# A change to a kernel

A Trainium2 kernel in Tile for eight cores. Each change is traced through the code before it is run; then its result is given, and at the end why.

## The inputs

From the reference program:

~~~python
D_MODEL = 1024
BATCH = 1
SEQ = 256
DEPTH = 2
N_MIXERS = 2
N_SSD_LAYERS = (DEPTH + 1) // 2
N_SC_LAYERS = DEPTH // 2
RMS_EPS = 1e-5
D_FF = 2816
SSD_EXPAND = 2
SSD_D_INNER = SSD_EXPAND * D_MODEL
SSD_HEAD_DIM = 64
SSD_N_HEADS = SSD_D_INNER // SSD_HEAD_DIM
SSD_N_GROUPS = 4
SSD_HEADS_PER_GROUP = SSD_N_HEADS // SSD_N_GROUPS
SSD_D_STATE = 128
SSD_CONV_W = 4
SSD_CHUNK = 128
SSD_CONV_DIM = SSD_D_INNER + 2 * SSD_N_GROUPS * SSD_D_STATE
SSD_IN_DIM = SSD_D_INNER + SSD_CONV_DIM + SSD_N_HEADS
SSD_DT_MIN = 1e-3
SSD_DT_MAX = 1e-1
SC_CONV_W = 3
kernel_name = "hybrid_ssd_shortconv_macaron"
_drawn_inputs = setup_float32
def setup_float32(seed: int = 0) -> dict:
    key = jax.random.key(0)
    ks = jax.random.split(key, 20)
    f32 = jnp.float32
    nrm = lambda k, shape, fan_in: jax.random.normal(k, shape, f32) * (fan_in ** -0.5)
    x = jax.random.normal(ks[0], (BATCH, SEQ, D_MODEL), f32)
    norm_w = 1.0 + 0.01 * jax.random.normal(ks[1], (DEPTH, 3, D_MODEL), f32)
    ffn_w_gate = nrm(ks[2], (DEPTH, 2, D_MODEL, D_FF), D_MODEL)
    ffn_w_up = nrm(ks[3], (DEPTH, 2, D_MODEL, D_FF), D_MODEL)
    ffn_w_down = nrm(ks[4], (DEPTH, 2, D_FF, D_MODEL), D_FF)
    ssd_w_in = nrm(ks[5], (N_SSD_LAYERS, D_MODEL, SSD_IN_DIM), D_MODEL)
    ssd_conv_w = nrm(ks[6], (N_SSD_LAYERS, SSD_CONV_W, SSD_CONV_DIM), SSD_CONV_W)
    ssd_conv_b = 0.01 * jax.random.normal(ks[7], (N_SSD_LAYERS, SSD_CONV_DIM), f32)
    dt0 = jnp.exp(jax.random.uniform(ks[8], (N_SSD_LAYERS, SSD_N_HEADS), f32)
                  * (math.log(SSD_DT_MAX) - math.log(SSD_DT_MIN)) + math.log(SSD_DT_MIN))
    ssd_dt_bias = dt0 + jnp.log(-jnp.expm1(-dt0))
    ssd_a_log = jnp.log(jax.random.uniform(ks[9], (N_SSD_LAYERS, SSD_N_HEADS), f32, 1.0, 16.0))
    ssd_d = 1.0 + 0.1 * jax.random.normal(ks[10], (N_SSD_LAYERS, SSD_N_HEADS), f32)
    ssd_norm_w = 1.0 + 0.01 * jax.random.normal(ks[11], (N_SSD_LAYERS, SSD_D_INNER), f32)
    ssd_w_out = nrm(ks[12], (N_SSD_LAYERS, SSD_D_INNER, D_MODEL), SSD_D_INNER)
    sc_w_in = nrm(ks[13], (N_SC_LAYERS, D_MODEL, 3 * D_MODEL), D_MODEL)
    sc_conv_w = nrm(ks[14], (N_SC_LAYERS, SC_CONV_W, D_MODEL), SC_CONV_W)
    sc_w_out = nrm(ks[15], (N_SC_LAYERS, D_MODEL, D_MODEL), D_MODEL)
    final_norm_w = 1.0 + 0.01 * jax.random.normal(ks[16], (D_MODEL,), f32)
    return {"x": x, "norm_w": norm_w, "ffn_w_gate": ffn_w_gate, "ffn_w_up": ffn_w_up,
            "ffn_w_down": ffn_w_down, "ssd_w_in": ssd_w_in, "ssd_conv_w": ssd_conv_w,
            "ssd_conv_b": ssd_conv_b, "ssd_dt_bias": ssd_dt_bias, "ssd_a_log": ssd_a_log,
            "ssd_d": ssd_d, "ssd_norm_w": ssd_norm_w, "ssd_w_out": ssd_w_out,
            "sc_w_in": sc_w_in, "sc_conv_w": sc_conv_w, "sc_w_out": sc_w_out,
            "final_norm_w": final_norm_w}
def setup_float32(seed=0):
    import zlib
    import numpy as np
    out = dict(_drawn_inputs(seed))
    spreads = {}
    factors = {'norm_w': 2.96,
     'ssd_conv_b': 4.222,
     'ssd_norm_w': 21.238,
     'final_norm_w': 32.724,
     'ssd_d': 8.0}
    for name, (base, spread) in spreads.items():
        noise = np.random.default_rng([zlib.crc32(name.encode()), seed]).standard_normal(out[name].shape)
        drawn = base * np.exp(spread * noise) if base else spread * noise
        out[name] = __import__('jax').numpy.asarray(drawn.astype(out[name].dtype))
    for name, factor in factors.items():
        out[name] = (out[name] * factor).astype(out[name].dtype)
    return out
def setup_inputs():
    return {k: jnp.asarray(v).astype(jnp.bfloat16) for k, v in setup_float32(0).items()}
~~~

## The kernel

This version passes the check below. Parts that the changes do not touch are left out, as marked.

~~~python
from concourse import mybir
import concourse.bass as bass
BF = mybir.dt.bfloat16
F32 = mybir.dt.float32
ALU = mybir.AluOpType
ACTF = mybir.ActivationFunctionType
ET = mybir.EngineType
D = 1024
FL = 352
EPS = 1e-5
SHARD = ("core_a", "core_b", "hbm")
def input_shard_spec():
    return {
# ... lines 14 to 17 left out
        "ssd_norm_w": (None, SHARD),
# ... lines 19 to 21 left out
        "sc_conv_w": (None, None, SHARD),
        "sc_w_out": (None, SHARD, None),
    }
def kernel(tc, ins, outs):
# ... lines 26 to 32 left out
    ):
        K = Kern(tc, nc, ins, outs, wp, cp, xp, sp, pp)
        K.build()
class Kern:
# ... lines 37 to 45 stand in the diff
        wp, cp = self.wp, self.cp
        self.wf = {}
        for i in range(4):
            self.wf[i] = (wp.tile([128, 8 * FL + 32], BF, name=f"wg{i}"), wp.tile([128, 8 * FL + 32], BF, name=f"wu{i}"),
                          wp.tile([128, 3, D], BF, name=f"wd{i}"))
        self.w_dt = wp.tile([128, 8, 4], BF, name="w_dt")
        self.w_xi = wp.tile([128, 8, 512], BF, name="w_xi")
# ... lines 53 to 57 left out
        self.stage2 = cp.tile([21, 128], BF, name="stage2")
# ... lines 59 to 61 left out
        self.xs = {(h, j): cp.tile([128, D], BF, name=f"xs{h}{j}") for h in range(2) for j in range(2)}
        self.xs_n = {0: 0, 1: 0}
    def ffn_pieces(self, i):
        ins, S = self.ins, self.nc.sync
        a, b = i // 2, i % 2
        g, u, d = self.wf[i]
        gs = ins["ffn_w_gate"][a, b].rearrange("(k p) f -> p k f", p=128)
        us = ins["ffn_w_up"][a, b].rearrange("(k p) f -> p k f", p=128)
        ds_ = ins["ffn_w_down"][a, b]
# ... lines 71 to 78 left out
    def loads_early(self):
        nc, ins, xp = self.nc, self.ins, self.xp
        V = nc.vector
        x = ins["x"]
        self.xin = {h: xp.tile([128, D], BF, name=f"x0_{h}") for h in range(2)}
        nc.sync.dma_start(out=self.xin[0][:], in_=x[0, 0:128, :])
        nc.scalar.dma_start(out=self.stage[:], in_=ins["norm_w"].rearrange("a b (k p) -> (a b k) p", p=128))
        f0 = self.ffn_pieces(0)
        for p in f0[0:2]:
            p()
        nc.sync.dma_start(out=self.xin[1][:], in_=x[0, 128:256, :])
# ... lines 90 to 96 stand in the diff
        V.memset(self.brow[:], 0.0)
        for h in range(2):
# ... lines 99 to 111 stand in the diff
        pid, S = self.pid_sp, nc.sync
        win = ins["ssd_w_in"][0].rearrange("(k p) f -> p k f", p=128)
        gsp = (pid // 2) * 128
        S.dma_start(out=self.w_dt[:], in_=win[:, :, bass.ds(pid * 4 + 5120, 4)])
        S.dma_start(out=self.w_xi[:, :, 256:384], in_=win[:, :, bass.ds(gsp + 4096, 128)])
        S.dma_start(out=self.w_xi[:, :, 384:512], in_=win[:, :, bass.ds(gsp + 4608, 128)])
        cb = ins["ssd_conv_b"]
        for j, n in enumerate(("ssd_dt_bias", "ssd_a_log", "ssd_d")):
            S.dma_start(out=self.h4[:, j, :], in_=ins[n][0:1, :].to_broadcast([128, 4]))
        S.dma_start(out=self.brow[0:1, 0:256], in_=cb[:, bass.ds(pid * 256, 256)])
        S.dma_start(out=self.brow[0:1, 256:384], in_=cb[:, bass.ds(gsp + 2048, 128)])
        S.dma_start(out=self.brow[0:1, 384:512], in_=cb[:, bass.ds(gsp + 2560, 128)])
        scw = ins["sc_w_in"][0].rearrange("(k p) f -> p k f", p=128)
        f1, f2, f3 = self.ffn_pieces(1), self.ffn_pieces(2), self.ffn_pieces(3)
        sc = [lambda j=j: S.dma_start(out=self.w_sc[:, :, j * 128:(j + 1) * 128],
                                      in_=scw[:, :, bass.ds(pid * 128 + j * 1024, 128)]) for j in range(3)]
        self.queue = {
            ("send", 0, 0): [lambda: S.dma_start(out=self.w_xi[:, :, 0:256], in_=win[:, :, bass.ds(pid * 256 + 2048, 256)])],
            ("gath", 0, 0): [lambda: S.dma_start(out=self.w_z[:], in_=win[:, :, bass.ds(pid * 256, 256)])],
            ("send", 0, 1): [lambda: S.dma_start(out=self.w_so[:], in_=ins["ssd_w_out"][0].rearrange("(m p) f -> p m f", p=128))],
# ... lines 132 to 139 left out
            ("gath", 2, 1): [lambda: S.dma_start(out=self.w_sco[:], in_=ins["sc_w_out"][0])],
            ("send", 3, 0): f3[0:2],
            ("gath", 3, 0): f3[2:3],
            ("send", 3, 1): f3[3:4] + f3[5:6],
# ... lines 144 to 149 stand in the diff
    def consts_early(self):
        nc, cp = self.nc, self.cp
        V, P = nc.vector, nc.gpsimd
        identf = cp.tile([128, 128], F32, name="identf")
        P.memset(identf[:], 0.0)
        P.affine_select(out=identf[:], in_=identf[:], compare_op=ALU.not_equal, fill=1.0,
# ... lines 156 to 162 left out
        self.ident = cp.tile([128, 128], BF, name="ident")
        self.ident32 = cp.tile([128, 128], F32, name="ident32")
        self.identf = identf
    def consts_ident(self):
        V = self.nc.vector
        V.tensor_copy(self.ident[:], self.identf[:])
        V.tensor_scalar(self.ident32[:], self.identf[:], 32.0, None, ALU.mult)
    def consts_mid(self):
        nc, cp = self.nc, self.cp
        V, P = nc.vector, nc.gpsimd
        self.sel1 = cp.tile([128, 128], BF, name="sel1")
        self.selh = cp.tile([128, 128], BF, name="selh")
        self.selr = cp.tile([128, 128], BF, name="selr")
        for t in (self.sel1, self.selh, self.selr):
            V.memset(t[:], 0.0)
        with nc.allow_low_precision("one-hot sum"):
            V.tensor_reduce(out=self.sel1[:, 0:16], in_=self.ident.rearrange("p (r t) -> p t r", t=16),
                            axis=mybir.AxisListType.X, op=ALU.add)
        V.tensor_scalar(self.selh[:, 0:16], self.sel1[:, 0:16], 0.5, None, ALU.mult)
        V.tensor_copy(self.selr[:, 0:16], self.ident[:, 0:16])
        self.triu = cp.tile([128, 128], F32, name="triu")
        P.memset(self.triu[:], 1.0)
        P.affine_select(out=self.triu[:], in_=self.triu[:], compare_op=ALU.is_ge, fill=0.0,
                        base=0, pattern=[[1, 128]], channel_multiplier=-1)
        self.mneg = cp.tile([128, 128], BF, name="mneg")
        P.memset(self.mneg[:], 0.0)
        P.affine_select(out=self.mneg[:], in_=self.mneg[:], compare_op=ALU.is_ge, fill=-1e30,
# ... lines 190 to 192 left out
        P.memset(self.xpad[:], 0.0)
        P.memset(self.xapad[:], 0.0)
    def consts_norm(self):
        nc, cp = self.nc, self.cp
        ps = self.pp.tile([128, 48], BF, name="msc", tag="R1")
        nc.tensor.transpose(ps[:], self.stage[:], self.ident[0:48, 0:48])
# ... lines 199 to 201 left out
    def consts_cols(self):
        nc, cp = self.nc, self.cp
        V = nc.vector
        ps = self.pp.tile([128, 22], BF, name="msc2", tag="R1")
        nc.tensor.transpose(ps[:, 0:21], self.stage2[:], self.ident[0:21, 0:21])
        self.cols2 = cp.tile([128, 24], F32, name="cols2")
        V.tensor_copy(self.cols2[:, 0:21], ps[:, 0:21])
# ... lines 209 to 220 stand in the diff
        self.h4f = cp.tile([128, 3, 4], F32, name="h4f")
        V.tensor_copy(self.h4f[:], self.h4[:])
        self.dh = cp.tile([128, 4], F32, name="dh")
# ... lines 224 to 228 left out
        self.na = cp.tile([128, 4], F32, name="na")
        A.activation(self.na[:], self.h4f[:, 1, :], ACTF.Exp)
# ... lines 231 to 233 left out
        for e in range(2):
            V.tensor_tensor(out=pb[:, :, e, :], in0=idv[:, :, 0, :], in1=idv[:, :, 1, :], op=ALU.add)
        self.triub = cp.tile([128, 128], BF, name="triub")
        V.tensor_copy(self.triub[:], self.triu[:])
    def consts_late(self):
        for k in range(3):
            self.nc.vector.tensor_scalar(self.cds[:, k, :], self.ident[:], self.cols2[:, 16 + k:17 + k], None, ALU.mult)
    def scale_wso(self, m, eng):
        w, c = self.w_so[:, m, :], self.cols2[:, 19 + m:20 + m]
        if eng == "A":
            self.nc.scalar.activation(w, w, ACTF.Copy, scale=c)
        else:
            self.nc.vector.tensor_scalar(w, w, c, None, ALU.mult)
    def warm(self, n, tag):
        T = self.nc.tensor
        ps = self.pp.tile([128, 128], F32, name="warm", tag=tag)
        for _ in range(n):
            T.matmul(ps[:], self.ones_b[:], self.ones_b[:], start=True, stop=True)
    def T(self, h, i):
        self.T_sq(h, i)
        self.T_pe(h, i)
        self.T_ev(h, i)
    def T_sq(self, h, i):
        if i > 0:
            self.cc.wait_inc(*self.pend_x.pop(h), acquire=[self.xin[h][:]])
        self.sq_act(h)
        self.sq_inv(h)
    def sq_act(self, h):
        nc, sp = self.nc, self.sp
# ... lines 263 to 265 left out
    def sq_inv(self, h):
        nc, sp = self.nc, self.sp
        iv = sp.tile([128, 1], F32, name="inv", tag=f"inv{h}")
        st = sp.tile([128, 1], F32, name="sst", tag=f"sst{h}")
# ... lines 270 to 272 left out
    def T_pe(self, h, i):
        nc, sp, pp = self.nc, self.sp, self.pp
        xin = self.xin[h]
        pz = pp.tile([128, 2, 128], BF, name="xTz_ps", tag="R0")
        p0 = pp.tile([128, 4, 128], BF, name="xT0_ps", tag="xt0")
        p1 = pp.tile([128, 2, 128], BF, name="xT1_ps", tag="xt1")
        for k in range(8):
            out = pz[:, k, :] if k < 2 else p0[:, k - 2, :] if k < 6 else p1[:, k - 6, :]
            nc.tensor.transpose(out, xin[:, k * 128:(k + 1) * 128], self.ident[:])
        self.tp[h] = (pz, p0, p1)
    def T_ev(self, h, i):
        nc, sp, pp = self.nc, self.sp, self.pp
        xin = self.xin[h]
        pz, p0, p1 = self.tp[h]
        xT = sp.tile([128, 8, 128], BF, name="xT", tag=f"xT{h}")
        for k in (0, 2, 4):
            src = pz[:] if k == 0 else p0[:, k - 2:k, :]
            nc.vector.tensor_tensor(out=xT[:, k:k + 2, :], in0=src,
                                    in1=self.nw[:, i, k:k + 2].unsqueeze(2).to_broadcast([128, 2, 128]), op=ALU.mult)
        for k in (6, 7):
            nc.scalar.activation(xT[:, k, :], p1[:, k - 6, :], ACTF.Copy, scale=self.nw[:, i, k:k + 1])
        self.xT[h] = xT
    def IB(self, h):
        self.IB_dg(h)
        self.IB_mm(h)
    def IB_dg(self, h):
        self.dg = self.sp.tile([128, 128], F32, name="dg", tag="dg")
        self.nc.vector.tensor_scalar(self.dg[:], self.ident32[:], self.inv[h][:], None, ALU.mult)
    def IB_mm(self, h):
        nc, sp, pp = self.nc, self.sp, self.pp
        ib = pp.tile([128, 128], F32, name="ib", tag="xt1")
        nc.tensor.matmul(ib[:], self.ones32[:], self.dg[:], start=True, stop=True)
        ibs = sp.tile([128, 128], F32, name="ibs", tag=f"ibs{h}")
        nc.scalar.copy(ibs[:], ib[:])
        self.ib[h] = ibs
    KO = tuple(range(8))
    def proj(self, out, w, c0, xT):
        for j, k in enumerate(self.KO):
            self.nc.tensor.matmul(out, w[:, k, c0:c0 + 128], xT[:, k, :], start=j == 0, stop=j == 7)
    def fproj(self, out, w, c0, xT):
        for j, k in enumerate(self.KO):
            self.nc.tensor.matmul(out, w[:, k * FL + c0:k * FL + c0 + 128], xT[:, k, :], start=j == 0, stop=j == 7)
# ... lines 315 to 325 stand in the diff
        gs = sp.tile([128, 3, 128], F32, name="gs", tag="gs")
        nc.vector.tensor_tensor(out=gs[:], in0=self.gp[:], in1=self.ib[h].unsqueeze(1).to_broadcast([128, 3, 128]), op=ALU.mult)
        sg = sp.tile([128, 3, 128], F32, name="sg", tag="sg")
        nc.scalar.activation(sg[:], gs[:], ACTF.Silu)
        self.sg[h] = sg
    def upp(self, h, f):
        nc, sp, pp = self.nc, self.sp, self.pp
        u = self.wf[f][1]
        u01 = pp.tile([128, 2, 128], F32, name="u01", tag="Y")
        u2 = pp.tile([128, 128], F32, name="u2", tag="D1")
        for m in range(2):
            self.fproj(u01[:, m, :], u, m * 128, self.xT[h])
        self.fproj(u2[:], u, 256, self.xT[h])
# ... lines 339 to 345 stand in the diff
    def down(self, h, f, step):
        aT, wd = self.aT[h], self.wf[f][2]
        self.out_mm([(aT[:, 0, :], wd[:, 0, :]), (aT[:, 1, :], wd[:, 1, :]), (aT[0:96, 2, :], wd[0:96, 2, :])])
    def outproj(self, h, step, pairs, extra=None):
        self.out_mm(pairs)
        self.out_ev(h, step, extra)
    def out_mm(self, pairs):
        nc, pp = self.nc, self.pp
        n = len(pairs)
        self.dp = [pp.tile([128, 512], F32, name=f"dp{j}", tag=f"D{j}") for j in range(2)]
        for j in range(2):
            for q, (a, wt) in enumerate(pairs):
                nc.tensor.matmul(self.dp[j][:], a, wt[:, j * 512:(j + 1) * 512], start=q == 0, stop=q == n - 1)
    def out_ev(self, h, step, extra=None):
# ... lines 360 to 367 stand in the diff
            nc.vector.tensor_tensor(out=pay[:, D + 1:D + 2], in0=ex, in1=pay[:, D:D + 1], op=ALU.subtract)
        rv = self.rbuf[step, h]
        s = self.sems.pop()
        inc = self.cc.remote_dma_broadcast_einops(rv[:], pay, remote_sem=s, rearrange="R (S t) f -> S (R t) f")
        self.pend_r[h] = (s, inc)
        self.release(("send", step, h), last)
    def gnorm(self, h):
        nc, sp, pp = self.nc, self.sp, self.pp
        rv = self.rbuf[1, h]
        self.cc.wait_inc(*self.pend_r.pop(h), acquire=[rv[:]])
        pr = pp.tile([128, 1], F32, name="pr", tag="xt1")
        for e in range(2):
            nc.tensor.matmul(pr[:], self.pairm[:], rv[:, D + e:D + e + 1], start=e == 0, stop=e == 1)
        st = sp.tile([128, 1], F32, name="gst", tag="gst")
        nc.vector.tensor_scalar(st[:], pr[:], float(512 * EPS), 1.0 / 512, ALU.add, ALU.mult)
        iv = sp.tile([128, 1], F32, name="giv", tag="giv")
        nc.gpsimd.tensor_tensor(out=iv[:], in0=st[:], in1=self.mhalf[:], op=ALU.pow)
        self.giv = iv
    def gsel(self):
        nc, sp, iv = self.nc, self.sp, self.giv
        self.sels = sp.tile([128, 128], BF, name="sels", tag="sels")
        nc.vector.tensor_scalar(self.sels[:], self.sel1[:], iv[:], None, ALU.mult)
# ... lines 390 to 416 stand in the diff
        self.pend_x[h] = (s, inc)
        self.xin[h] = xb
# ... lines 419 to 426 stand in the diff
            for m in range(2):
# ... lines 428 to 454 stand in the diff
        V.scalar_tensor_tensor(out=dt[:], in0=self.dvv[:], scalar=0.0, in1=l1[:], op0=ALU.max, op1=ALU.add)
        ac = sp.tile([128, 4], F32, name="ac", tag="ac")
        V.scalar_tensor_tensor(out=ac[:], in0=dt[:], scalar=-1.0, in1=self.na[:], op0=ALU.mult, op1=ALU.mult)
        ah = sp.tile([128, 2, 4], BF, name="ah", tag=f"ah{h}")
        V.tensor_copy(ah[:, 0, :], ac[:])
        V.tensor_tensor(out=self.up[:, 2:4, lo:lo + 128], in0=self.xb[:], in1=ibb, op=ALU.mult)
        V.tensor_tensor(out=ah[:, 1, :], in0=ac[:], in1=ah[:, 0, :], op=ALU.subtract)
        hd = sp.tile([128, 4], F32, name="hd", tag=f"hd{h}")
        V.tensor_scalar(hd[:], dt[:], 0.5, None, ALU.mult)
        V.tensor_tensor(out=self.up[:, 0:2, lo:lo + 128], in0=xx[:], in1=ibb, op=ALU.mult)
        self.hd[h], self.ah[h] = hd, ah
    def ssd2a(self, h):
        nc, sp, pp = self.nc, self.sp, self.pp
        V, A, T = nc.vector, nc.scalar, nc.tensor
        ah = self.ah[h]
        cs = pp.tile([128, 4], F32, name="cs", tag="xt1")
        for e in range(2):
            T.matmul(cs[:], self.triub[:], ah[:, e, :], start=e == 0, stop=e == 1)
        ab = pp.tile([128, 4, 128], F32, name="ab", tag="R1" if h else "D0")
        for q in range(4):
            for e in range(2):
                T.matmul(ab[:, q, :], ah[:, e, q:q + 1].to_broadcast([128, 128]), self.triub[:],
# ... lines 477 to 479 left out
        if h == 1:
            self.E = sp.tile([128, 4, 128], BF, name="E", tag="E")
            A.activation(self.E[:], ab[:], ACTF.Exp)
        else:
            self.de = sp.tile([128, 4], F32, name="de", tag="de")
            V.tensor_tensor(out=self.de[:], in0=ab[:, :, 127], in1=self.nacs[:], op=ALU.add)
        self.abp = ab
    def ssd2b(self, h):
        nc, sp, pp = self.nc, self.sp, self.pp
        V, A, T = nc.vector, nc.scalar, nc.tensor
        o = h * 128
        ab, nacs = self.abp, self.nacs
        bc = pp.tile([128, 2, 128], F32, name="bcp", tag="X")
# ... lines 493 to 497 left out
        xc = pp.tile([128, 256], F32, name="xc", tag="Y")
        for c in range(2):
            for k in range(4):
                T.matmul(xc[:, c * 128:(c + 1) * 128], self.up[:, c, o + k:o + k + 128], self.cdx[:, k, c, :],
                         start=(c == 0 and k == 0), stop=False, skip_group_check=True)
        T.matmul(xc[:], self.ones_b[:], self.brow[:, 0:256], start=False, stop=True, skip_group_check=True)
        L = sp.tile([128, 4, 128], BF, name="L", tag="L")
        bt = sp.tile([128, 2, 128], F32, name="bt", tag="bt")
        xt = sp.tile([128, 256], F32, name="xt", tag="xt")
        A.activation(bt[:], bc[:], ACTF.Tanh, scale=0.5)
        for q in range(2):
            A.activation(L[:, q, :], ab[:, q, :], ACTF.Exp, bias=nacs[:, q:q + 1])
        if h == 0:
            self.B2 = self.cp.tile([128, 2, 2, 128], BF, name="B2")
        V.scalar_tensor_tensor(out=self.B2[:, h], in0=bt[:], scalar=1.0, in1=bc[:], op0=ALU.add, op1=ALU.mult)
        A.activation(xt[:], xc[:], ACTF.Tanh, scale=0.5)
        for q in range(2, 4):
            A.activation(L[:, q, :], ab[:, q, :], ACTF.Exp, bias=nacs[:, q:q + 1])
        if h == 0:
            self.dec = sp.tile([128, 4], F32, name="dec", tag="dec")
            A.activation(self.dec[:], self.de[:], ACTF.Exp)
        x2 = sp.tile([128, 4, 64], F32, name="x2", tag="x2")
        V.scalar_tensor_tensor(out=x2.rearrange("p a b -> p (a b)"), in0=xt[:], scalar=1.0, in1=xc[:], op0=ALU.add, op1=ALU.mult)
        self.Lm, self.x2 = L, x2
    def ssd3(self, h):
        nc, sp, pp = self.nc, self.sp, self.pp
        V, A, T = nc.vector, nc.scalar, nc.tensor
        xT, ib, L, x2, hd = self.xT[h], self.ib[h], self.Lm, self.x2, self.hd[h]
        nb = 1 + h
        cbp = pp.tile([128, nb, 128], F32, name="cbp", tag="X")
        zp = pp.tile([128, 2, 128], F32, name="zp", tag="R0")
        self.proj(zp[:, 0, :], self.w_z, 0, xT)
        for b in range(nb):
            T.matmul(cbp[:, b, :], self.B2[:, b, 0, :], self.B2[:, h, 1, :], start=True, stop=True)
        self.proj(zp[:, 1, :], self.w_z, 128, xT)
        cb = sp.tile([128, nb, 128], BF, name="cb", tag=f"cb{h}")
        A.activation(cb[:], cbp[:], ACTF.Copy, scale=0.25)
# ... lines 535 to 556 stand in the diff
        xD, M = self.xD, self.M
        yp = pp.tile([128, 2, 128], F32, name="yp", tag="Y")
        for p in range(2):
            T.matmul(yp[:, p, :], xD[:, 2 * p:2 * p + 2, :].rearrange("p a b -> p (a b)"), self.ident[:], start=True, stop=False)
            for e in range(2):
                if h == 1:
                    T.matmul(yp[:, p, :], self.xapad[:, p, e, :], self.Mo[:, 2 * p + e, :], start=False, stop=False)
                T.matmul(yp[:, p, :], self.xpad[:, h, p, e, :], M[:, 2 * p + e, :], start=False, stop=e == 1)
        z2 = sp.tile([128, 2, 128], F32, name="z2", tag="z2")
        V.scalar_tensor_tensor(out=z2[:], in0=self.zt[:], scalar=1.0, in1=self.zs[:], op0=ALU.add, op1=ALU.mult)
        gT = sp.tile([128, 2, 128], BF, name="gT", tag=f"gT{h}")
        V.scalar_tensor_tensor(out=gT[:], in0=yp[:], scalar=0.5, in1=z2[:], op0=ALU.mult, op1=ALU.mult)
        gq = sp.tile([128, 2, 128], BF, name="gq", tag=f"gq{h}")
        V.tensor_tensor(out=gq[:], in0=gT[:], in1=gT[:], op=ALU.mult)
        self.gT[h], self.gq[h] = gT, gq
    def xap(self):
        for e in range(2):
            self.nc.vector.tensor_tensor(out=self.xapad[:, :, e, e * 64:e * 64 + 64], in0=self.xpad[:, 0, :, e, e * 64:e * 64 + 64],
                                         in1=self.dec[:, e::2].unsqueeze(2).to_broadcast([128, 2, 64]), op=ALU.mult)
    def ssd5(self, h):
# ... lines 577 to 583 stand in the diff
        self.outproj(h, 1, [(gT[:, p, :], self.w_so[:, p, :]) for p in range(2)], extra=rowsq)
    def SC_a(self, h):
# ... lines 586 to 597 stand in the diff
        V.tensor_tensor(out=t1[:], in0=self.sc12[:], in1=ib.unsqueeze(1).to_broadcast([128, 2, 128]), op=ALU.mult)
        V.tensor_tensor(out=self.cup[:, 2 + h * 128:2 + h * 128 + 128], in0=t1[:, 0, :], in1=t1[:, 1, :], op=ALU.mult)
        self.bg = sp.tile([128, 128], F32, name="sct0", tag="sct0")
        V.tensor_tensor(out=self.bg[:], in0=self.sc0[:], in1=ib[:], op=ALU.mult)
    def SC_b(self, h, o, i):
        nc, sp, pp = self.nc, self.sp, self.pp
        c0 = h * 128
        vp = pp.tile([128, 128], F32, name="vp", tag="X")
        for k in range(3):
            nc.tensor.matmul(vp[:], self.cds[:, k, :], self.cup[:, c0 + k:c0 + k + 128], start=k == 0, stop=k == 2)
# ... lines 608 to 614 stand in the diff
        xin = self.xin[h]
        C = 576
        self.cc.wait_inc(*self.pend_x.pop(h), acquire=[xin[:]])
        s1 = sp.tile([128, 1], F32, name="ss1", tag=f"ss1{h}")
        s2 = sp.tile([128, 1], F32, name="ss2", tag=f"ss2{h}")
        j1 = sp.tile([128, D], BF, name="j1", tag="j1")
        nc.scalar.activation(j1[:, 0:C], xin[:, 0:C], ACTF.Square, accum_out=s1[:])
        V.scalar_tensor_tensor(out=j1[:, C:], in0=xin[:, C:], scalar=1.0, in1=xin[:, C:],
                               op0=ALU.mult, op1=ALU.mult, accum_out=s2[:])
        xl = sp.tile([128, 8, 128], BF, name="xl", tag="xT0").rearrange("p a b -> p (a b)").bitcast(F32)
        xr = sp.tile([128, 8, 128], BF, name="xr", tag="xT1").rearrange("p a b -> p (a b)").bitcast(F32)
        P.tensor_tensor(out=xr[:, 0:384], in0=xin[:, 640:1024], in1=self.fw[:, 640:1024], op=ALU.mult)
        st = sp.tile([128, 1], F32, name="sst", tag=f"sst{h}")
        V.tensor_scalar(st[:], s1[:], s2[:], float(D * EPS), ALU.add, ALU.add)
        iv = sp.tile([128, 1], F32, name="inv", tag=f"inv{h}")
        P.tensor_tensor(out=iv[:], in0=st[:], in1=self.mhalf[:], op=ALU.pow)
        V.tensor_tensor(out=xl, in0=xin[:, 0:512], in1=self.fw[:, 0:512], op=ALU.mult)
        V.tensor_tensor(out=xr[:, 384:512], in0=xin[:, 512:640], in1=self.fw[:, 512:640], op=ALU.mult)
        y = sp.tile([128, D + 2], BF, name="yo", tag=f"pay{h}")[:, 0:D]
        V.tensor_scalar(y[:, 0:512], xl, iv[:], None, ALU.mult)
        nc.scalar.activation(y[:, 640:1024], xr[:, 0:384], ACTF.Copy, scale=iv[:])
# ... lines 636 to 647 stand in the diff
        for st in range(6):
            for h in range(2):
                w = D + (2 if st == 1 else 0)
                self.rbuf[st, h] = xp.tile([128, w], BF, name=f"rb{st}{h}")
                self.gbuf[st, h] = xp.tile([128, D], BF, name=f"gb{st}{h}")
                shared += [self.rbuf[st, h][:], self.gbuf[st, h][:]]
# ... lines 654 to 659 left out
    def program(self):
        nc = self.nc
        A = nc.scalar
        self.consts_early()
        self.loads_early()
        A.preload_act_table_set("silu_and_others")
# ... lines 666 to 762 stand in the diff
~~~

## The check

Each version is built for the chip and then run in the instruction-level simulator with its race detector on. The run must end, and the outputs must be finite and agree with the reference within bounds. A version can fail by a data race, a semaphore race, a deadlock, NaN or inf, wrong values, a read of memory that it has not written, or a refusal by the build. The simulator fills memory that was never written with NaN and refuses most reads of bytes that still belong to an earlier tile. Tile gives a tile its slot at its first write; tiles of one tag take their slots in the order in which the code first writes them, while other ready work may be reordered; a deadlock over slots is found when the kernel is built. The race detector takes semaphore waits and drains, with what follows from them, as order. Queue order serves between TensorE's matmuls and transposes, except in the row-tile case below; on another engine it does not order a compute instruction's write after an earlier compute instruction's read, whatever the distance. It also counts as data races, when nothing orders them, two engines on one PSUM bank and 32-partition quadrant, reads included; two matmuls from different row tiles of one tiling mode into one bank and quadrant; and two Pool instructions in which different Q7 cores both read or both write the same 16 partitions, the cores being counted from each operand's start partition. A wait on an engine's compute instruction covers its earlier compute instructions. Most reads of SBUF or PSUM bytes last written under another tensor's name are refused, padding included.

## Change 1, to the kernel above

~~~diff
--- before.py
+++ after.py
@@ -37,9 +37,9 @@
     def __init__(self, tc, nc, ins, outs, wp, cp, xp, sp, pp):
         self.tc, self.nc, self.ins, self.outs = tc, nc, ins, outs
         self.wp, self.cp, self.xp, self.sp, self.pp = wp, cp, xp, sp, pp
-    def after(self, inst, anchor):
-        if anchor is not None:
-            self.tc.add_manual_dep(inst.ins, anchor.ins.name,
+    def after(self, inst, anchors):
+        for a in anchors:
+            self.tc.add_manual_dep(inst.ins, a.ins.name,
                                    mybir.DependencyInfo(mybir.DependencyClass.Sync, mybir.DependencyReason.SCHED_ONLY),
                                    reason="keep the DMA queues free for the exchanges")
     def alloc(self):
@@ -90,7 +90,7 @@
         for p in f0[2:]:
             p()
         self.pid_sp = nc.sync.partition_id()
-        pid_pl = nc.gpsimd.partition_id()
+        self.pid_pl = pid_pl = nc.gpsimd.partition_id()
         for h in range(2):
             V.memset(self.xs[h, 0][:], 0.0)
         self.consts_ident()
@@ -99,13 +99,6 @@
             V.memset(self.xs[h, 1][:], 0.0)
         for h in range(2):
             nc.gpsimd.dma_start(out=self.xs[h, 0][0:16, :], in_=x[0, bass.ds(pid_pl * 16 + h * 128, 16), :])
-        gpl = (pid_pl // 2) * 128
-        cw, st, P = ins["ssd_conv_w"][0], self.stage2, nc.gpsimd
-        P.dma_start(out=st[0:8, :], in_=cw[:, bass.ds(pid_pl * 256, 256)].rearrange("k (c p) -> k c p", p=128))
-        P.dma_start(out=st[8:12, :], in_=cw[:, bass.ds(gpl + 2048, 128)])
-        P.dma_start(out=st[12:16, :], in_=cw[:, bass.ds(gpl + 2560, 128)])
-        P.dma_start(out=st[16:19, :], in_=ins["sc_conv_w"][0])
-        P.dma_start(out=st[19:21, :], in_=ins["ssd_norm_w"].rearrange("a (m p) -> (a m) p", p=128))
         for g, u, _ in self.wf.values():
             V.memset(g[:, 8 * FL:], 0.0)
             V.memset(u[:, 8 * FL:], 0.0)
@@ -144,6 +137,14 @@
             ("gath", 3, 1): f3[4:5],
             ("send", 4, 0): [lambda: S.dma_start(out=self.fw[:], in_=ins["final_norm_w"][:].unsqueeze(0).to_broadcast([128, D]))],
         }
+    def loads_rows(self):
+        gpl = (self.pid_pl // 2) * 128
+        cw, st, P = self.ins["ssd_conv_w"][0], self.stage2, self.nc.gpsimd
+        P.dma_start(out=st[0:8, :], in_=cw[:, bass.ds(self.pid_pl * 256, 256)].rearrange("k (c p) -> k c p", p=128))
+        P.dma_start(out=st[8:12, :], in_=cw[:, bass.ds(gpl + 2048, 128)])
+        P.dma_start(out=st[12:16, :], in_=cw[:, bass.ds(gpl + 2560, 128)])
+        P.dma_start(out=st[16:19, :], in_=self.ins["sc_conv_w"][0])
+        P.dma_start(out=st[19:21, :], in_=self.ins["ssd_norm_w"].rearrange("a (m p) -> (a m) p", p=128))
     def release(self, key, anchor):
         for p in self.queue.pop(key, []):
             self.after(p(), anchor)
@@ -209,12 +210,15 @@
         self.cdx = cp.tile([128, 4, 2, 128], BF, name="cdx")
         self.cdb = cp.tile([128, 4, 2, 128], BF, name="cdb")
         self.cds = cp.tile([128, 3, 128], BF, name="cds")
-    def consts_diag(self):
+    def consts_diag(self, part):
         V, A = self.nc.vector, self.nc.scalar
-        for k in range(4):
+        for k in range(2 * part, 2 * part + 2):
             for c in range(2):
-                V.tensor_scalar(self.cdb[:, k, c, :], self.ident[:], self.cols2[:, 8 + 4 * c + k:9 + 4 * c + k], None, ALU.mult)
                 A.activation(self.cdx[:, k, c, :], self.ident[:], ACTF.Copy, scale=self.cols2[:, k * 2 + c:k * 2 + c + 1])
+        if part == 0:
+            for k in range(4):
+                for c in range(2):
+                    V.tensor_scalar(self.cdb[:, k, c, :], self.ident[:], self.cols2[:, 8 + 4 * c + k:9 + 4 * c + k], None, ALU.mult)
     def consts_ssd(self):
         nc, cp = self.nc, self.cp
         V, A = nc.vector, nc.scalar
@@ -315,11 +319,13 @@
     def gate(self, h, f):
         gp = self.pp.tile([128, 3, 128], F32, name="gp", tag="X")
         g = self.wf[f][0]
+        self.IB_dg(h)
         for k in range(8):
+            if k == 6:
+                self.IB_mm(h)
             for m in range(3):
                 self.nc.tensor.matmul(gp[:, m, :], g[:, k * FL + m * 128:k * FL + m * 128 + 128], self.xT[h][:, k, :],
                                       start=k == 0 and m == 0, stop=k == 7, skip_group_check=True)
-        self.IB(h)
         self.gp = gp
     def silu(self, h):
         nc, sp = self.nc, self.sp
@@ -339,7 +345,8 @@
         si = sp.tile([128, 3, 128], F32, name="si", tag="si")
         aT = sp.tile([128, 3, 128], BF, name="aT", tag=f"aT{h}")
         V = nc.vector
-        V.tensor_tensor(out=si[:], in0=self.sg[h][:], in1=self.ib[h].unsqueeze(1).to_broadcast([128, 3, 128]), op=ALU.mult)
+        V.tensor_tensor(out=si[:, 0:2, :], in0=self.sg[h][:, 0:2, :], in1=self.ib[h].unsqueeze(1).to_broadcast([128, 2, 128]), op=ALU.mult)
+        V.tensor_tensor(out=si[:, 2, :], in0=self.sg[h][:, 2, :], in1=self.ib[h][:], op=ALU.mult)
         V.tensor_tensor(out=aT[:, 0:2, :], in0=u01[:], in1=si[:, 0:2, :], op=ALU.mult)
         V.tensor_tensor(out=aT[:, 2, :], in0=u2[:], in1=si[:, 2, :], op=ALU.mult)
         self.aT[h] = aT
@@ -360,8 +367,8 @@
         nc, sp = self.nc, self.sp
         w = D + (2 if extra is not None else 0)
         pay = sp.tile([128, D + 2], BF, name="pay", tag=f"pay{h}")[:, 0:w]
-        nc.vector.tensor_copy(pay[:, 0:512], self.dp[0][:])
-        last = nc.scalar.copy(pay[:, 512:1024], self.dp[1][:])
+        last = [nc.vector.tensor_copy(pay[:, 0:512], self.dp[0][:]),
+                nc.scalar.copy(pay[:, 512:1024], self.dp[1][:])]
         if extra is not None:
             ex = extra()
             nc.vector.tensor_copy(pay[:, D:D + 1], ex)
@@ -390,27 +397,39 @@
     def red(self, h, step):
         self.red_mm(h, step)
         self.red_ev(h, step)
-    def red_mm(self, h, step):
+    def red_pre(self, h, full=False):
+        nc, pp = self.nc, self.pp
+        xo = self.xs[h, self.xs_n[h]]
+        rp1 = pp.tile([128, 512], F32, name="rp1", tag="R1")
+        nc.tensor.matmul(rp1[:], self.selr[:], xo[:, 512:1024], start=True, stop=False)
+        self.pre[h] = rp1
+    def red_mm(self, h, step, act=False):
         nc, pp = self.nc, self.pp
         rv = self.rbuf[step, h]
-        xo = self.xs[h, self.xs_n[h]]
         sel = self.sel1 if step == 4 else self.selh
-        rp = [pp.tile([128, 512], F32, name=f"rp{q}", tag=f"R{q}") for q in range(2)]
-        nc.tensor.matmul(rp[1][:], self.selr[:], xo[:, 512:1024], start=True, stop=False)
+        if h not in self.pre:
+            self.red_pre(h)
+        rp0 = pp.tile([128, 512], F32, name="rp0", tag="R0")
+        rp1 = self.pre.pop(h)
+        if act:
+            nc.tensor.matmul(rp0[:], self.selr[:], self.xs[h, self.xs_n[h]][:, 0:512], start=True, stop=False)
         if step == 1:
             sel = self.sels
         else:
             self.cc.wait_inc(*self.pend_r.pop(h), acquire=[rv[:]])
-        for q in range(2):
-            nc.tensor.matmul(rp[q][:], sel[:], rv[:, q * 512:(q + 1) * 512], start=q == 0, stop=True)
-        self.rp = rp
-    def red_ev(self, h, step):
+        nc.tensor.matmul(rp0[:], sel[:], rv[:, 0:512], start=not act, stop=True)
+        nc.tensor.matmul(rp1[:], sel[:], rv[:, 512:1024], start=False, stop=True)
+        self.rp = (rp0, rp1)
+    def red_ev(self, h, step, act=False):
         nc, rp = self.nc, self.rp
         j = self.xs_n[h]
         xo, xn = self.xs[h, j], self.xs[h, 1 - j]
         self.xs_n[h] = 1 - j
-        nc.vector.tensor_tensor(out=xn[0:16, 0:512], in0=rp[0][0:16, :], in1=xo[0:16, 0:512], op=ALU.add)
-        last = nc.scalar.copy(xn[0:16, 512:1024], rp[1][0:16, :])
+        if act:
+            a = nc.scalar.copy(xn[0:16, 0:512], rp[0][0:16, :])
+        else:
+            a = nc.vector.tensor_tensor(out=xn[0:16, 0:512], in0=rp[0][0:16, :], in1=xo[0:16, 0:512], op=ALU.add)
+        last = [a, nc.scalar.copy(xn[0:16, 512:1024], rp[1][0:16, :])]
         xb = self.gbuf[step, h]
         s = self.sems.pop()
         inc = self.cc.remote_dma_broadcast_einops(xb[:], xn[0:16, :], remote_sem=s, repeat="R t f -> S (R t) f")
@@ -419,8 +438,9 @@
         self.release(("gath", step, h), last)
     def ssd1a(self, h):
         nc, sp, pp = self.nc, self.sp, self.pp
-        V, T = nc.vector, nc.tensor
+        V, A, T = nc.vector, nc.scalar, nc.tensor
         xT = self.xT[h]
+        xx = pp.tile([128, 2, 128], F32, name="xx", tag="Y")
         dp = pp.tile([128, 4], F32, name="dtp", tag="D1")
         self.xb = pp.tile([128, 2, 128], F32, name="xb", tag="X")
         for k in range(8):
@@ -428,27 +448,27 @@
                 T.matmul(self.xb[:, m, :], self.w_xi[:, k, 256 + m * 128:384 + m * 128], xT[:, k, :],
                          start=k == 0 and m == 0, stop=k == 7, skip_group_check=True)
             T.matmul(dp[:], xT[:, k, :], self.w_dt[:, k, :], start=k == 0, stop=k == 7)
+        for m in range(2):
+            self.proj(xx[:, m, :], self.w_xi, m * 128, xT)
+        self.IB_dg(h)
         i32 = sp.tile([128, 1], F32, name="i32", tag="i32")
         V.tensor_scalar(i32[:], self.inv[h][:], 32.0, None, ALU.mult)
         dv = sp.tile([128, 4], F32, name="dv", tag="dv")
         V.scalar_tensor_tensor(out=dv[:], in0=dp[:], scalar=i32[:], in1=self.h4f[:, 0, :], op0=ALU.mult, op1=ALU.add)
-        self.na_ = sp.tile([128, 4], F32, name="nab", tag="nab")
-        V.scalar_tensor_tensor(out=self.na_[:], in0=dv[:], scalar=-1.0, in1=dv[:], op0=ALU.mult, op1=ALU.min)
-        self.dvv = dv
-        self.IB_dg(h)
-    def ssd1b(self, h):
-        nc, sp, pp = self.nc, self.sp, self.pp
-        V, A, T = nc.vector, nc.scalar, nc.tensor
+        na = sp.tile([128, 4], F32, name="nab", tag="nab")
+        V.scalar_tensor_tensor(out=na[:], in0=dv[:], scalar=-1.0, in1=dv[:], op0=ALU.mult, op1=ALU.min)
         e1 = sp.tile([128, 4], F32, name="e1", tag="e1")
-        A.activation(e1[:], self.na_[:], ACTF.Exp)
+        A.activation(e1[:], na[:], ACTF.Exp)
         l1 = sp.tile([128, 4], F32, name="l1", tag="l1")
         A.activation(l1[:], e1[:], ACTF.Ln, bias=1.0)
+        self.dvv, self.l1, self.xx = dv, l1, xx
+    def ssd1b(self, h):
+        nc, sp, pp = self.nc, self.sp, self.pp
+        V, A, T = nc.vector, nc.scalar, nc.tensor
+        l1, xx = self.l1, self.xx
         self.IB_mm(h)
         A.preload_act_table_set("exp_and_others")
         ib = self.ib[h]
-        xx = pp.tile([128, 2, 128], F32, name="xx", tag="Y")
-        for m in range(2):
-            self.proj(xx[:, m, :], self.w_xi, m * 128, self.xT[h])
         lo = 3 + h * 128
         ibb = ib.unsqueeze(1).to_broadcast([128, 2, 128])
         dt = sp.tile([128, 4], F32, name="dt", tag="dt")
@@ -535,22 +555,22 @@
         for e in range(2):
             V.tensor_tensor(out=self.xpad[:, h, :, e, e * 64:e * 64 + 64], in0=x2[:, e::2, :],
                             in1=hd[:, e::2].unsqueeze(2).to_broadcast([128, 2, 64]), op=ALU.mult)
+        M = sp.tile([128, 4, 128], BF, name="M", tag="M")
+        V.tensor_tensor(out=M[:], in0=L[:], in1=cb[:, h, :].unsqueeze(1).to_broadcast([128, 4, 128]), op=ALU.mult)
         xD = sp.tile([128, 4, 64], BF, name="xD", tag="xD")
         V.tensor_tensor(out=xD[:], in0=x2[:], in1=self.dh.unsqueeze(2).to_broadcast([128, 4, 64]), op=ALU.mult)
-        self.zp, self.cb, self.xD = zp, cb, xD
+        self.zp, self.cb, self.xD, self.M = zp, cb, xD, M
     def ssd3b(self, h):
         sp, V, A = self.sp, self.nc.vector, self.nc.scalar
-        zp, cb, xD, L, ib = self.zp, self.cb, self.xD, self.Lm, self.ib[h]
+        zp, cb, ib = self.zp, self.cb, self.ib[h]
         zs = sp.tile([128, 2, 128], F32, name="zs", tag="zs")
         V.tensor_tensor(out=zs[:], in0=zp[:], in1=ib.unsqueeze(1).to_broadcast([128, 2, 128]), op=ALU.mult)
         zt = sp.tile([128, 2, 128], F32, name="zt", tag="zt")
         A.activation(zt[:], zs[:], ACTF.Tanh, scale=0.5)
-        M = sp.tile([128, 4, 128], BF, name="M", tag="M")
-        V.tensor_tensor(out=M[:], in0=L[:], in1=cb[:, h, :].unsqueeze(1).to_broadcast([128, 4, 128]), op=ALU.mult)
         if h == 1:
             self.Mo = sp.tile([128, 4, 128], BF, name="Mo", tag="Mo")
             V.tensor_tensor(out=self.Mo[:], in0=self.E[:], in1=cb[:, 0, :].unsqueeze(1).to_broadcast([128, 4, 128]), op=ALU.mult)
-        self.M, self.zs, self.zt = M, zs, zt
+        self.zs, self.zt = zs, zt
     def ssd4(self, h):
         nc, sp, pp = self.nc, self.sp, self.pp
         V, A, T = nc.vector, nc.scalar, nc.tensor
@@ -577,7 +597,7 @@
         T = self.nc.tensor
         gT, gq = self.gT[h], self.gq[h]
         def rowsq():
-            sq = self.pp.tile([128, 1], F32, name="sq", tag="xt1")
+            sq = self.pp.tile([128, 1], F32, name="sq", tag="R0")
             for p in range(2):
                 T.matmul(sq[:], gq[:, p, :], self.ones_b[:, 0:1], start=p == 0, stop=p == 1)
             return sq[:]
@@ -586,12 +606,14 @@
         pp = self.pp
         self.sc12 = pp.tile([128, 2, 128], F32, name="sc12", tag="X")
         self.sc0 = pp.tile([128, 128], F32, name="sc0", tag="Y")
+        self.IB_dg(h)
         for k in range(8):
+            if k == 6:
+                self.IB_mm(h)
             for m in (1, 2, 0):
                 out = self.sc0[:] if m == 0 else self.sc12[:, m - 1, :]
                 self.nc.tensor.matmul(out, self.w_sc[:, k, m * 128:m * 128 + 128], self.xT[h][:, k, :],
                                       start=k == 0 and m != 2, stop=k == 7, skip_group_check=True)
-        self.IB(h)
     def SC_ev(self, h):
         sp, V, ib = self.sp, self.nc.vector, self.ib[h]
         t1 = sp.tile([128, 2, 128], F32, name="sct1", tag="sct1")
@@ -608,7 +630,7 @@
         bv = sp.tile([128, 128], BF, name="bv", tag="bv")
         nc.vector.tensor_tensor(out=bv[:], in0=vp[:], in1=self.bg[:], op=ALU.mult)
         self.out_mm([(bv[:], self.w_sco[:])])
-        self.then_T(h, 4, o, i)
+        self.then_T(h, 4, o, i, late=i == 4)
     def final(self, h):
         nc, sp = self.nc, self.sp
         V, P = nc.vector, nc.gpsimd
@@ -636,12 +658,13 @@
         V.tensor_scalar(y[:, 512:640], xr[:, 384:512], iv[:], None, ALU.mult)
         rows = slice(h * 128, (h + 1) * 128)
         nc.sync.dma_start(out=self.outs[0][0, rows, 0:512], in_=y[:, 0:512])
-        nc.scalar.dma_start(out=self.outs[0][0, rows, 512:1024], in_=y[:, 512:1024])
+        (nc.scalar if h else nc.sync).dma_start(out=self.outs[0][0, rows, 512:1024], in_=y[:, 512:1024])
     def build(self):
         tc, nc, xp = self.tc, self.nc, self.xp
         self.rbuf, self.gbuf = {}, {}
         self.xT, self.inv, self.ib, self.sg, self.aT = {}, {}, {}, {}, {}
         self.pend_r, self.pend_x = {}, {}
+        self.pre = {}
         self.tp, self.ab, self.L, self.dv = {}, {}, {}, {}
         self.hd, self.ah, self.gT, self.gq = {}, {}, {}, {}
         shared = []
@@ -666,97 +689,106 @@
         self.warm(22, "X")
         self.consts_norm()
         self.T(0, 0)
-        self.warm(16, "X")
+        self.loads_rows()
+        self.warm(10, "X")
         self.consts_mid()
         self.gate(0, 0)
         self.T(1, 0)
         self.silu(0)
         self.upp(0, 0)
-        self.gate(1, 0)
-        self.silu(1)
         self.down(0, 0, 0)
         self.out_ev(0, 0)
         self.consts_cols()
-        self.consts_diag()
-        self.upp(1, 0)
-        self.red(0, 0)
+        self.consts_diag(0)
+        self.ffn(1, 0, 0)
         A.preload_act_table_set("natural_log_exp_and_others")
-        self.down(1, 0, 0)
-        self.out_ev(1, 0)
         self.consts_ssd()
-        self.warm(8, "X")
-        self.T(0, 1)
         self.ssd1a(0)
         self.ssd1b(0)
         self.red_mm(1, 0)
+        self.red_ev(1, 0)
+        self.scale_wso(0, "A")
         self.ssd2a(0)
-        self.red_ev(1, 0)
         self.ssd2b(0)
-        self.scale_wso(0, "V")
-        self.scale_wso(1, "V")
         self.ssd3(0)
-        self.ssd3b(0)
         self.cc.wait_inc(*self.pend_x.pop(1), acquire=[self.xin[1][:]])
-        self.T_pe(1, 1)
-        self.ssd4(0)
-        self.T_ev(1, 1)
         self.sq_act(1)
         self.sq_inv(1)
+        self.ssd3b(0)
+        self.T_pe(1, 1)
+        self.T_ev(1, 1)
+        self.scale_wso(1, "A")
         A.preload_act_table_set("natural_log_exp_and_others")
+        self.ssd4(0)
         self.ssd1a(1)
         self.ssd5(0)
         self.ssd1b(1)
         self.ssd2a(1)
         self.xap()
+        self.gnorm(0)
         self.ssd2b(1)
-        self.gnorm(0)
+        self.gsel()
+        self.red_mm(0, 1)
+        self.red_ev(0, 1)
         self.ssd3(1)
+        A.preload_act_table_set("silu_and_others")
+        self.ssd3b(1)
+        self.ssd4(1)
+        self.T_sq(0, 2)
+        self.T_pe(0, 2)
+        self.T_ev(0, 2)
+        self.ssd5(1)
+        self.gate(0, 1)
+        self.silu(0)
+        self.gnorm(1)
+        self.upp(0, 1)
         self.gsel()
-        self.ssd3b(1)
-        A.preload_act_table_set("silu_and_others")
-        self.red(0, 1)
-        self.ssd4(1)
-        self.ssd5(1)
-        self.T(0, 2)
-        self.ffn(0, 1, 2)
+        self.red_mm(1, 1)
+        self.red_ev(1, 1)
+        self.down(0, 1, 2)
+        self.then_T(0, 2, 1, 2)
         self.ffn(1, 1, 2)
         self.consts_late()
         self.ffn(0, 2, 3)
         self.ffn(1, 2, 3)
         self.SC_a(0)
-        self.red_mm(1, 3)
+        self.red_mm(1, 3, act=True)
         self.SC_ev(0)
-        self.red_ev(1, 3)
+        self.red_ev(1, 3, act=True)
         self.SC_b(0, 1, 4)
         self.SC_a(1)
-        self.red_mm(0, 4)
+        self.red_mm(0, 4, act=True)
         self.SC_ev(1)
-        self.red_ev(0, 4)
+        self.red_ev(0, 4, act=True)
         self.SC_b(1, 0, 5)
         self.ffn(0, 3, 5)
         nc.vector.tensor_scalar(self.fw[:], self.fw[:], 32.0, None, ALU.mult)
         self.ffn(1, 3, 5)
+        self.final(0)
         self.red(1, 5)
-        self.final(0)
         self.final(1)
     def ffn(self, h, f, st):
         o = 1 - h
         prev = st - 1 if h == 0 else st
-        if prev == 1:
-            self.gnorm(o)
         self.gate(h, f)
-        if prev == 1:
-            self.gsel()
         self.red_mm(o, prev)
         self.silu(h)
         self.red_ev(o, prev)
+        if st == 0:
+            self.consts_diag(1)
         self.upp(h, f)
         self.down(h, f, st)
         self.then_T(h, st, o, prev + 1)
-    def then_T(self, h, st, o, i):
+    def then_T(self, h, st, o, i, late=False):
         if i < 6:
-            self.T_sq(o, i)
-        self.out_ev(h, st)
-        if i < 6:
+            if late:
+                self.out_ev(h, st)
+                self.T_sq(o, i)
+            else:
+                self.T_sq(o, i)
+                self.out_ev(h, st)
             self.T_pe(o, i)
+            self.red_pre(h)
             self.T_ev(o, i)
+        else:
+            self.out_ev(h, st)
~~~

### Trace

1. Hunks in order.
- `after` takes a list of anchors. `pid_pl` is kept as `self.pid_pl`. The five `stage2` loads move to `loads_rows`.
- `consts_diag(part)` splits `cdx` by k.
- `gate` and `SC_a` put `IB_dg` first and `IB_mm` (tag xt1) at k == 6.
- `upp` splits the `si` multiply.
- `out_ev` and `red_ev` pass lists as anchors.
- `red_pre` opens rp1 (R1) early. `act` adds the residual to rp0 (R0) on TensorE.
- `ssd1a` takes over `xx` (Y), e1 and l1. `M` moves into `ssd3`. rowsq moves from xt1 to R0.
- `final` changes one output queue.
- `build` and `program` are reordered. `then_T` gains `late` and `red_pre`.

2. Anchors. `release` hands `last` to `after`, which now runs `for a in anchors`. Both printed callers build two-element lists, and in `red_ev` `a` is bound in both branches. Lines 654-659 and parts of 71-78 are left out. The two printed `release` calls are consistent.

3. `loads_rows`. Is `stage2` filled before it is read? Rows 0:8, 8:12, 12:16, 16:19 and 19:21 make 21. The reader is `consts_cols`, after `out_ev(0, 0)`; `loads_rows` stands after `T(0, 0)`. `self.pid_pl` is set in `loads_early`, earlier still. The transpose reads all 21 rows, and all are written.

4. `consts_diag`. part 0 gives k = 0, 1 and all of `cdb`; part 1 gives k = 2, 3. Part 1 runs under `if st == 0` in `ffn`, and only `ffn(1, 0, 0)` has st 0. `ssd2b(0)`, which reads `cdx[:, k, c, :]` for k = 0..3, comes later. The columns used come from `consts_cols`, which precedes both parts.

5. `red_pre` arithmetic. rp1 gets `start=True` in `red_pre`, then `sel` times rv with `start=False`. rp0 gets `start=not act`: without act one matmul opens and closes it; with act selr opens it and sel accumulates. The residual is then counted once: act uses `nc.scalar.copy`, the other branch adds `xo`. In rp1 it comes only from selr. Each bank holds one group, so no other `first_mm` clears its bits, the hazard the Trainium skill's PSUM page describes.

6. Is the `xs` read by `red_pre` the current one? `xs_n[h]` flips in `red_ev(h, ...)`. After `out_ev(1,0)`, `red_pre(1)` reads xs[1,0], the initial rows; `red_mm(1, 0)` pops it; `red_ev(1,0)` then makes xs[1,1]. Middle: `then_T(0, 2, 1, 2)` does `red_pre(0)` after `red_ev(0, 1)`, and `red_mm(0,2)` pops it with no `red_ev(0)` between. Last: `then_T(0, 5, 1, 5)` pre-opens h = 0, and `ffn(1,3,5)` pops it. `then_T(1,5,0,6)` takes the else branch, so `red(1, 5)` opens its own. Rows 16..127 of both xs buffers are zeroed at load. No stale key survives.

7. Does another R1 tile get between an open rp1 and its closing? That would be a slot cycle. R1 users are msc, msc2, `ab` for h = 1, and rp1. msc and msc2 precede `ffn(1,0,0)`. The first pre, h = 1, is consumed before `ssd2a(0)`, whose `ab` uses D0. `ab` of h = 1 is written in `ssd2a(1)` with `pre` empty; its last printed readers are the L activations in `ssd2b(1)`, before `red_mm(0, 1)`. From `then_T(0,2,...)` onward only rp1 tiles use R1, alternating open, close, evacuate. No cycle on R1.

8. R0. Order: pz(0,1), rp0(1,0), zp(0), pz(1,1), sq(0), rp0(0,1), zp(1), pz(0,2), sq(1), rp0(1,1), pz(1,2). zp(0) is read by `ssd3b(0)`, placed before `T_pe(1, 1)`. zp(1) is read by `ssd3b(1)` before `T_pe(0, 2)`. sq is read in `out_ev` by the `ex` copies, ahead of the next R0 write. Each reader is coded before its successor's first write.

9. xt1, with ib now inside the gate. `gate(1,0)` follows `silu(0)` and `T_ev(1,0)`, so p1 is already drained. `IB_mm` writes xt1 while the gp group in X is open: a different bank. In the SSD stretch xt1 goes ib(0), cs(0), p1(1,1), ib(1), cs(1), pr(0), p1(0,2), ib(0), pr(1); each is read before the next first write, except that cs's reader is presumably in omitted lines 477-479 of `ssd2a`, before `gnorm`.

10. Y, X and D. xx(1) in Y is first written in `ssd1a(1)`, after `ssd4(0)` read yp into gT. xc(1) follows the xx read in `ssd1b(1)`. u01 of `upp(0,1)` follows yp(1)'s read in `ssd4(1)`. dtp(1) in D1 is read by dv before `ssd5(0)` writes dp1. u2 in D1 comes after `out_ev(1,1)` copied dp1, and its own read is in `upp`, before `down(0, 1, 2)`. X alternates xb, bcp, cbp, gp in code order with reads between.

11. Early names. `ssd1a` sets `self.dvv, self.l1, self.xx`; `ssd1b` reads them before any other `ssd1a`. `IB_dg(1)` in `ssd1a(1)` meets `IB_mm(1)` in `ssd1b(1)`, with only `ssd5(0)` between, which does not touch `self.dg`. `M` uses L and cb, both in scope in `ssd3`; `ssd4` reads `self.M`. `ssd4(0)` comes before `ssd3(1)`, so `M` and `xD` of h = 0 are consumed first.

12. Waits. `gnorm` pops `pend_r` for step 1, and `red_mm` skips its wait there. gnorm(0), gsel, red_mm(0,1), then gnorm(1), gsel, red_mm(1,1): `giv` and `sels` match h each time. `pend_x`: h = 1 is popped by hand after `red_ev(1,0)`; `T_sq(0, 2)` pops what `red_ev(0,1)` set; `T_sq(1,2)` what `red_ev(1,1)` set; `final(0)` pops after `red_ev(0,5)`. Every send precedes its wait in the same order on all cores. The 24 `sems.pop()` calls remain 24.

13. Weights. Does any use now precede its release? `scale_wso(0, "A")` follows `out_ev(1,0)`, which releases `("send", 0, 1)`. w_z, at `("gath", 0, 0)`, comes before `ssd3(0)`. `upp(0, 1)` now stands before `red_ev(1, 1)`, where earlier it came after. If wu1 were queued at `("gath", 1, 1)`, it would be read unwritten. The queue lines 132-139 are left out; nothing printed places it there, so the question stays open.

14. Tanh in `ssd3b(1)` now follows the silu preload. The Trainium skill's ScalarE page says the back end puts a load before an activation that needs one, so this costs time at most. The split `si` write covers rows 0:2 and 2 with matching [128,2,128] and [128,128] operands. ScalarE copying PSUM to bf16 SBUF is legal. `final(0)` before `red(1,5)` reuses the xT1 slot after `upp(1,3)`'s matmuls, coded earlier.

15. Weighing. No printed line yields a fault. The riskiest new access is rp1 held open in R1 across other work; it is closed by `rp1 = self.pre.pop(h)` coming before every other R1 first write. The remaining doubt is the hidden release slot of wu1 in step 13, which would be an unwritten read. The forecast is a pass.

Verdict before the run: it passes the check (chance of passing: 77 in 100).

### Result

The version passed the check.

## Why change 1 passed

A near version deadlocked:

~~~text
concourse.bass_interp.DeadlockException: Deadlock detected!
Tile sq_841 (needed by I-842, InstMatmult from kernel.py::602) is waiting for a slot of tag 'Y' of pool 'ps' (bufs=1); all of that tag's slots are held by xx_777.
If the tiles on a line above must be live at the same time, raise bufs= for their tag or give some of them another tag.
Core 0, ins I-843, InstMatmult from kernel.py::602 deadlocked waiting for instruction I-842, InstMatmult from kernel.py::602 to start in instruction I-843
Core 0, ins I-844, InstTensorCopy from kernel.py::374 deadlocked waiting for instruction I-843, InstMatmult from kernel.py::602 to complete in instruction I-844
[cut]
~~~

From that version to this one:

~~~diff
--- before.py
+++ after.py
@@ -598,5 +598,5 @@
         gT, gq = self.gT[h], self.gq[h]
         def rowsq():
-            sq = self.pp.tile([128, 1], F32, name="sq", tag="Y")
+            sq = self.pp.tile([128, 1], F32, name="sq", tag="R0")
             for p in range(2):
                 T.matmul(sq[:], gq[:, p, :], self.ones_b[:, 0:1], start=p == 0, stop=p == 1)
~~~

The easiest place to break was the slot for rowsq's `sq`, because this change also moves `xx` (tag Y) from `ssd1b` up into `ssd1a`. The program codes `self.ssd1a(1)`, `self.ssd5(0)`, `self.ssd1b(1)`. When `ssd5(0)` runs rowsq, `xx` of h = 1 is live in Y. Its reader, `V.tensor_tensor(out=self.up[:, 0:2, lo:lo + 128], in0=xx[:], ...)`, is in `ssd1b(1)`, coded after `sq`.

The near version gave `sq` tag Y. Its message says `sq_841`, needed by I-842, waits for tag 'Y' with bufs=1, held by `xx_777`. I-843 and the copy I-844 queue behind that. The message does not name the release's dependency; likely it is that later read of `xx`.

`tag="R0"` keeps it right. For h = 0 the previous R0 tile, pz of `T_pe(1, 1)`, is drained by `T_ev(1, 1)`. For h = 1, pz of `T_pe(0, 2)` is drained by `T_ev(0, 2)`; both precede `ssd5`. `sq` is read by the `ex` instructions in `out_ev` before the next rp0.

The rule, from the message and Tile's slot order: with one slot per tag, code a tile's first write after the last reader of the slot's holder where that reader depends on the write or on work queued behind it. In the kernel before the change, `sq` used xt1 and `xx` was first written in `ssd1b`, after `ssd5(0)`.

On a chip. No chip run of this version is shown, and a pass in the simulator leaves that open.

The trace in hindsight. The forecast was right. Step 8 decided it: it lists R0 as pz(1,1), sq(0), rp0(0,1) and pz(0,2), sq(1), rp0(1,1), and places each reader before the next first write. Recounted, the order holds. Step 10 has the other half, xx(1) live in Y from `ssd1a(1)` to `ssd1b(1)`, without drawing the contrast with `sq`. Step 1 is wrong that `build` is reordered: the diff only adds `self.pre = {}` to it. Step 9 guessed cs's reader in left-out lines, step 2 rested partly on unseen lines, and step 13 left wu1's release open. The pass settles step 13: the build and run met no unwritten read of that weight.

To carry over. When a PSUM tile's first write is moved earlier in a kernel with one slot per tag, list each tile first written between its new place and its last reader, and check that none has the same tag.
